# A change to a kernel

A Trainium2 kernel in Tile. Each change is traced through the code before it is run; then its result is given, and at the end why.

## The inputs

From the reference program:

~~~python
D_MODEL = 1024
BATCH = 1
SEQ = 256
DEPTH = 1
HEAD_DIM = 64
DIL_GROUPS = ((128, 1), (512, 4), (2048, 16))
A_HEADS_PER_GROUP = 4
A_HEADS = A_HEADS_PER_GROUP * len(DIL_GROUPS)
A_OUT = A_HEADS_PER_GROUP * HEAD_DIM
B_HEADS = 4
B_V_DIM = 2 * HEAD_DIM
B_OUT = B_HEADS * B_V_DIM
C_HEADS = 4
C_OUT = C_HEADS * HEAD_DIM
IDX_HEADS = 8
IDX_DIM = 64
TOPK_MAX = 256
D_FF = 2816
NUM_BUCKETS = 32
MAX_DISTANCE = 2048
BIAS_HEADS = A_HEADS + B_HEADS + C_HEADS
Q_BLOCK = 128
RMS_EPS = 1e-6
A_QKV_COLS = 3 * A_HEADS * HEAD_DIM
B_QK_COLS = 4 * B_HEADS * HEAD_DIM
B_V_COLS = B_HEADS * B_V_DIM
C_COLS = C_HEADS * HEAD_DIM + 2 * HEAD_DIM
IDX_COLS = IDX_HEADS * IDX_DIM + IDX_DIM + IDX_HEADS
GATE_COLS = 3 * D_MODEL
N_IN = A_QKV_COLS + B_QK_COLS + B_V_COLS + C_COLS + IDX_COLS + GATE_COLS
DEPTH_2 = 2
MEM_LEN = 256
MLA_HEADS = 8
MLA_NOPE = 64
MLA_ROPE = 32
MLA_V = 64
MLA_Q_RANK = 384
MLA_KV_RANK = 256
ROPE_BASE = 10000.0
NSA_HEADS = 8
NSA_KV_HEADS = 2
NSA_DH = 64
def setup_inputs(seed=0):
    out = dict(first_inputs(seed))
    for name, value in second_inputs(seed + 1).items():
        if name != "x":
            out[name + "_2"] = value
    return out
def setup_inputs(seed=0):
    import zlib
    import numpy as np
    out = dict(_drawn_inputs(seed))
    spreads = {}
    factors = {'diff_lambda': 6.145,
     'ffn2_norm': 3.001,
     'ln_in_g_2': 2.715,
     'ln_mem_g_2': 8.0,
     'ln_mem_b_2': 5.563,
     'mla_cq_g_2': 8.0,
     'mla_ckv_g_2': 8.0,
     'nsa_pe_k_2': 8.0,
     'nsa_w1_k_2': 3.304,
     'nsa_b1_k_2': 8.0,
     'nsa_w2_k_2': 3.446,
     'nsa_pe_v_2': 8.0,
     'nsa_b1_v_2': 8.0,
     'ffn_conv_b_2': 6.474}
    for name, (base, spread) in spreads.items():
        noise = np.random.default_rng([zlib.crc32(name.encode()), seed]).standard_normal(out[name].shape)
        drawn = base * np.exp(spread * noise) if base else spread * noise
        out[name] = __import__('jax').numpy.asarray(drawn.astype(out[name].dtype))
    for name, factor in factors.items():
        out[name] = (out[name] * factor).astype(out[name].dtype)
    return out
~~~

## The kernel

This version passes the check below. Parts that the changes do not touch are left out, as marked.

~~~python
import math
from contextlib import ExitStack
import numpy as np
import concourse.bacc as bacc
import concourse.bass as bass
import concourse.tile as tile
from concourse import bass_utils, mybir
F32 = mybir.dt.float32
F32R = mybir.dt.float32r
BF16 = mybir.dt.bfloat16
AF = mybir.ActivationFunctionType
ALU = mybir.AluOpType
AX = mybir.AxisListType.X
S = 256
D = 1024
DFF = 2816
NEG = -float(2.0 ** 100)
SENT = -3.0e38
ALPHA = 4.0 ** 0.25
DIL = ((128, 1), (512, 4), (2048, 16))
P = 128
NRAW, NSPLIT, NPT, CV = 2, 4, 4, 512
def cols(*rs):
    return np.concatenate([np.arange(a, b) for a, b in rs])
def weight_plan():
# ... lines 26 to 34 left out
    c0 = bv + 512
# ... lines 36 to 48 left out
    for l in range(2):
        L = str(l)
# ... lines 51 to 62 left out
    return plan
def pack_weight(inp, entry):
    src, layer, groups, kc = entry
    if isinstance(src, tuple):
# ... lines 67 to 84 left out
VEC = ["ffn1_norm", "mix_norm", "ffn2_norm", "ln_in_g_2", "ln_in_b_2", "ln_mem_g_2", "ln_mem_b_2"]
VEC_L = ["ln1_g_2", "ln1_b_2", "ln2_g_2", "ln2_b_2", "ln3_g_2", "ln3_b_2"]
def rel_bucket(dist):
    n = np.maximum(dist, 0)
    nf = np.maximum(n, 1).astype(np.float32)
    large = 16 + (np.log(nf / np.float32(16)) / np.float32(math.log(128)) * np.float32(16)).astype(np.int32)
    return np.where(n < 16, n, np.minimum(large, 31))
# ... lines 92 to 132 left out
def pack(inp):
    arrays, where = {}, {}
    arrays["x"] = inp["x"].reshape(2, P, D)
    arrays["mem"] = inp["mem_2"].reshape(2, P, D)
    for name, entry in weight_plan().items():
        arrays["w_" + name], where[name] = pack_weight(inp, entry)
    rows = [inp[v].reshape(D) for v in VEC]
    for l in range(2):
        rows += [inp[v][l] for v in VEC_L]
    arrays["vec"] = np.stack(rows)
    arrays["rel_bias"] = inp["rel_bias"]
    arrays["dlam"] = inp["diff_lambda"].reshape(1, 256)
    qk = inp["qk_gain"].reshape(6, 64).T
    arrays["qkg"] = np.concatenate([np.concatenate([qk, qk], axis=0), inp["diff_out_norm"].reshape(P, 1)], axis=1)
    lps = []
    for l in range(2):
        parts = [inp["mla_cq_g_2"][l].reshape(3, P).T, inp["mla_ckv_g_2"][l].reshape(2, P).T,
                 inp["nsa_b1_k_2"][l].reshape(P, 1), inp["nsa_b1_v_2"][l].reshape(P, 1)]
        for s in "kv":
            pe = inp["nsa_pe_" + s + "_2"][l].T
            parts.append(np.concatenate([pe, pe], axis=0))
        w2 = inp["nsa_w2_k_2"][l]
        parts += [w2, w2, inp["nsa_w2_v_2"][l]]
        cw = np.concatenate([inp["ffn_conv_w_2"][l], inp["ffn_conv_b_2"][l][None]], axis=0)
        parts.append(cw.reshape(4, 44, P).transpose(2, 0, 1).reshape(P, 176))
        lps.append(np.concatenate(parts, axis=1))
# ... lines 159 to 167 left out
class Kern:
    def __init__(self, tc, ctx, a, where):
        self.tc, self.nc, self.a, self.where = tc, tc.nc, a, where
        nc = self.nc
        pool = lambda n, b=1, **k: ctx.enter_context(tc.tile_pool(name=n, bufs=b, **k))
        self.cst = pool("cst")
        self.wp = pool("wp")
        self.act = pool("act")
        self.tmp = pool("tmp", 2)
        self.sm = pool("sm", 8)
        self.ps = pool("ps", 2, space=bass.MemoryType.PSUM)
        self.X = [self.act.tile([P, D], F32, name=f"X{t}") for t in range(2)]
        self.xT = [self.act.tile([P, 8, S], F32R, name="xT" + x) for x in "hl"]
        nc.sync.dma_start(self.X[0], a["x"][0])
        self.ident = self.const("ident", [P, P], F32)
        self.mhalf = self.cst.tile([P, 16], F32, name="mhalf")
        nc.vector.memset(self.mhalf, -0.5)
        self.deferred = []
        self.jobs = []
    def gain_first(self, wk):
        nc, v = self.nc, self.a["vec"]
        row = wk.tile([1, D], F32, name="row", bufs=1)
        nc.sync.dma_start(row, bass.AP(tensor=v.tensor, offset=v.offset, ap=[[0, 1], [1, D]]))
        ones = wk.tile([1, P], F32, name="ones", bufs=1)
        nc.vector.memset(ones, 1.0)
        g = [self.acc() for n in range(2)]
        for n in range(2):
            nc.tensor.matmul(g[n], ones, row[:, n * 512:n * 512 + 512], start=True, stop=True)
        return g
    def const(self, name, shape, dt, pool=None):
        t = (pool or self.cst).tile(shape, dt, name="c_" + name)
        self.nc.sync.dma_start(t, self.a["c_" + name])
        return t
    def acc(self, shape=(P, 512)):
        return self.ps.tile(list(shape), F32, name="acc", tag="acc", bufs=4)
    def mm(self, shape=(P, 512)):
        return self.ps.tile(list(shape), F32, name="mm", tag="mm", bufs=2)
    def tp(self, shape=(P, 512)):
        return self.ps.tile(list(shape), F32, name="tp", tag="tp", bufs=2)
    def small(self, n, name="sm"):
        return self.sm.tile([P, n], F32, name=name, tag=f"sm{n}")
    def later(self, f):
        if f is not None:
            self.deferred.append(f)
    def flush(self):
        fs, self.deferred = self.deferred, []
        for f in fs:
            f()
    def fill(self, n=1):
        for _ in range(n):
            if self.jobs:
                self.jobs.pop(0)()
# ... lines 220 to 222 left out
        live = []
        def stage(g):
            nonlocal done, used
            ok = next(g, None) is not None
            done += 1
            while used < len(fills) and used * total < done * len(fills):
                fills[used]()
                used += 1
            return ok
# ... lines 232 to 240 left out
    def piece(self, name, i, pool=None):
        nc = self.nc
        off, n, width = self.where[name][i]
        src = self.a["w_" + name]
        raw = self.wp.tile([P, 2048], F32, name="wraw", tag="wraw", bufs=NRAW)
        hi, lo = [(pool or self.wp).tile([P, 2048], F32R, name="w" + x, tag="w" + x, bufs=2 if pool else NSPLIT)
                  for x in ("hi", "lo")]
        cut = n // 2 if name == "ffn1_gu" and i < 2 else n
        for j in range(0, n, cut):
            nc.sync.dma_start(raw[:, j:j + cut],
                              bass.AP(tensor=src.tensor, offset=src.offset + off + j, ap=[[n, P], [1, cut]]))
        for j in range(0, n, CV):
            e = min(n, j + CV)
            self.split(hi[:, j:e], lo[:, j:e], raw[:, j:e])
        v = lambda z: z[:, :n].rearrange("p (c n) -> p c n", n=width)
        return v(hi), v(lo)
    def product(self, out, pairs, first=True, last=True):
        n = len(pairs)
        for i, (x, y) in enumerate(((0, 0), (0, 1), (1, 0))):
            for j, (L, R) in enumerate(pairs):
                self.nc.tensor.matmul(out, L[x], R[y], start=first and i == j == 0, stop=last and i == 2 and j == n - 1)
    def split(self, hi, lo, src):
        self.nc.scalar.activation(hi, src, AF.Copy)
        self.nc.vector.tensor_tensor(lo, src, hi, op=ALU.subtract)
    def gain(self, i):
        g = self.act.tile([P, D], F32, name="gain", tag="gain", bufs=2)
        v = self.a["vec"]
        self.nc.sync.dma_start(g, bass.AP(tensor=v.tensor, offset=v.offset + i * D, ap=[[0, P], [1, D]]))
        return g
    def power(self, src, scale, eps):
        n = src.shape[-1]
        v = self.small(n, "pv")
        self.nc.vector.tensor_scalar(v, src, scale, eps, op0=ALU.mult, op1=ALU.add)
        r = self.small(n, "pr")
        self.nc.gpsimd.tensor_tensor(r, v, self.mhalf[:, :n], op=ALU.pow)
        return r
    def rms_x(self, t, g):
        nc = self.nc
        xn = self.tmp.tile([P, D], F32, name="xn", tag="xn")
        ss = self.small(1, "ss")
        nc.scalar.activation(xn, self.X[t], AF.Square, accum_out=ss)
        r = self.power(ss, 1.0 / D, 1e-6)
        for j in range(2):
            sl = slice(j * 512, j * 512 + 512)
            nc.vector.scalar_tensor_tensor(xn[:, sl], self.X[t][:, sl], r, g[j], op0=ALU.mult, op1=ALU.mult)
        return xn
    def layer_norm(self, x, g, b):
        nc = self.nc
        st = self.sm.tile([P, 2, 6], F32, name="st", tag="st")
        for j in range(2):
            nc.vector.bn_stats(st[:, j], x[:, j * 512:j * 512 + 512])
        mv = self.small(2, "mv")
        nc.vector.bn_aggr(mv, st)
        r = self.power(mv[:, 1:2], 1.0, 1e-5)
        for j in range(2):
            sl = slice(j * 512, j * 512 + 512)
            nc.vector.scalar_tensor_tensor(x[:, sl], x[:, sl], mv[:, 0:1], g[:, sl], op0=ALU.subtract, op1=ALU.mult)
            nc.vector.scalar_tensor_tensor(x[:, sl], x[:, sl], r, b[:, sl], op0=ALU.mult, op1=ALU.add)
        return x
    def transpose(self, src, n):
        p = self.tp((P, n, P))
        for c in range(n):
            self.nc.tensor.transpose(p[:, c], src[:, c * P:(c + 1) * P], self.ident)
        return p
    def to_xT(self, t, src, dst=None):
        hi, lo = self.half(dst or self.xT, t)
        for j in range(2):
            p = self.transpose(src[:, j * 512:j * 512 + 512], 4)
            self.split(hi[:, j * 4:j * 4 + 4], lo[:, j * 4:j * 4 + 4], p)
    def half(self, xT, t):
        return [z[:, :, t * P:t * P + P] for z in xT]
    def hand_over(self, srcs, fills=1, both=False):
        self.to_xT(0, srcs[0])
        self.fill(fills)
        if both:
            self.to_xT(1, srcs[1])
        else:
            self.later(lambda: self.to_xT(1, srcs[1]))
    def units(self, name, xT, evac, groups=None, kp=2, outer="g"):
        info = self.where[name]
        ws = {}
        def unit(g, t):
            for gg in ([g] if outer == "g" else range(len(info) // kp)):
                if gg not in ws:
                    ws[gg] = [self.piece(name, gg * kp + k) for k in range(kp)]
            w = ws[g]
            width = info[g * kp][2]
            kc = info[g * kp][1] // width
            ps = self.mm()
            for k in range(kp):
                self.product(ps[:, :width], [([z[:, k * kc + c, t * P:t * P + P] for z in xT], [z[:, c] for z in w[k]])
                                             for c in range(kc)], k == 0, k == kp - 1)
            self.flush()
            self.later(evac(g, t, ps[:, :width]))
        gs = range(len(info) // kp) if groups is None else groups
        order = [(g, t) for g in gs for t in range(2)] if outer == "g" else [(g, t) for t in range(2) for g in gs]
        return [lambda g=g, t=t: unit(g, t) for g, t in order]
    def unitsT(self, name, xT, evac, groups=None):
        def unit(g):
            w = self.piece(name, g)
            ps = self.mm((P, 2, S))
            for f in range(2):
                self.product(ps[:, f], [([z[:, k, f * P:f * P + P] for z in w], [z[:, k] for z in xT]) for k in range(8)])
            self.flush()
            self.later(evac(g, ps))
        return [lambda g=g: unit(g) for g in (range(len(self.where[name])) if groups is None else groups)]
    def run(self, us):
        for u in us:
            u()
    def down_units(self, name, hT, accs, wk):
        pieces = {}
        def run(t, *chunks):
            for i in chunks:
                if i not in pieces:
                    pieces[i] = self.piece(name, i, wk)
            for i, n in [(i, n) for i in chunks for n in range(2)]:
                w = pieces[i]
                self.product(accs[t][n], [(hT(t, i, c), [z[:, c, n * 512:n * 512 + 512] for z in w]) for c in range(2)],
                             i == 0, i == 10)
        return run
    def swiglu(self, f, wk, norm, extra={}):
        nc = self.nc
        accs = [[self.acc() for n in range(2)] for t in range(2)]
        H, W = {}, {}
        def up(t, i):
            if i not in W:
                W[i] = [self.piece(f + "_gu", i * 2 + k) for k in range(2)]
            w = W[i]
            ps = self.mm()
            for k in range(2):
                self.product(ps, [([z[:, 4 * k + c, t * P:t * P + P] for z in self.xT], [z[:, c] for z in w[k]])
                                  for c in range(4)], k == 0, k == 1)
            self.flush()
            th = wk.tile([P, 256], F32, name="th", tag="th")
            nc.scalar.activation(th, ps[:, :256], AF.Tanh, scale=0.5)
            h1 = wk.tile([P, 256], F32, name="h1", tag="h1")
            nc.vector.scalar_tensor_tensor(h1, th, 1.0, ps[:, :256], op0=ALU.add, op1=ALU.mult)
            h2 = wk.tile([P, 256], F32, name="h2", tag="h2")
            nc.vector.tensor_tensor(h2, h1, ps[:, 256:], op=ALU.mult)
            def turn():
                p = self.transpose(h2, 2)
                hh, hl = H[t, i] = [wk.tile([P, 2, P], F32R, name="h" + x, tag=f"h{x}{t}", bufs=3) for x in "hl"]
                self.split(hh, hl, p)
            self.later(turn)
        dn = self.down_units(f + "_dn", lambda t, i, c: [z[:, c] for z in H[t, i]], accs, wk)
        def resid(t):
            for n in range(2):
                sl = slice(n * 512, n * 512 + 512)
                nc.vector.scalar_tensor_tensor(self.X[t][:, sl], accs[t][n], 0.25, self.X[t][:, sl],
                                               op0=ALU.mult, op1=ALU.add)
            return norm(t)
        for i in range(11):
            up(0, i)
            up(1, i)
            if i in extra:
                extra[i]()
            if i:
                dn(0, i - 1)
                if i < 10:
                    dn(1, i - 1)
        self.flush()
        dn(0, 10)
        r0 = resid(0)
        dn(1, 9, 10)
        return r0, resid(1)
    def softmax_rows(self, ps, n, p, sums):
        nc = self.nc
        nm = self.small(4, "nm")
        nc.vector.tensor_reduce(nm[:, :n], ps, axis=AX, op=ALU.max, negate=True)
        for h in range(n):
            nc.scalar.activation(p[:, h], ps[:, h], AF.Exp, bias=nm[:, h:h + 1], accum_out=sums[:, h:h + 1])
    def p_transposed(self, p, n, wk, on_act=False):
        nc = self.nc
        pt = wk.tile([P, 4, P], F32, name="pt", tag="pt", bufs=NPT)
        t = self.transpose(p, n)
        if on_act:
            nc.scalar.activation(pt[:, :n], t, AF.Copy)
        else:
            nc.vector.tensor_copy(pt[:, :n], t)
        return pt
    def qk_norm(self, ps, nh, wk):
        nc = self.nc
        q = wk.tile([P, 512], F32, name="qn", tag="w2k", bufs=4)
        w = q[:, :nh * 64].rearrange("p (h e) -> p h e", e=64)
        nc.scalar.activation(q[:, :nh * 64], ps, AF.Square)
        ss = self.small(8, "ss8")
        nc.vector.tensor_reduce(ss[:, :nh], w, axis=AX, op=ALU.add)
        r = self.power(ss[:, :nh], 1.0 / 64, 1e-6)
        nc.vector.tensor_tensor(w, ps.rearrange("p (h e) -> p h e", e=64), r[:, :, None].to_broadcast([P, nh, 64]),
                                op=ALU.mult)
        return q
    def bias_tables(self, wk):
        nc = self.nc
        rb = wk.tile([32, 20], F32, name="rb")
        nc.sync.dma_start(rb, self.a["rel_bias"])
        big = wk.tile([P, 8, 384], F32, name="big", tag="late")
        oh = big[:32, :4]
        nc.sync.dma_start(oh, self.a["c_onehot"])
        self.udram = self.tc.dram_tile([20, 384], F32, name="udram")
        for i, (lo, hi) in enumerate(((0, 4), (4, 8), (8, 12), (12, 20))):
            p = self.tp()
            nc.tensor.matmul(p[:hi - lo, :384], rb[:, lo:hi], oh[:, i], start=True, stop=True)
            u, n = big[:8, 4 + i % 2], big[:8, 6 + i % 2]
            nc.sync.dma_start(n[:hi - lo], self.a["c_uneg"][lo:hi])
            nc.vector.tensor_tensor(u[:hi - lo], p[:hi - lo, :384], n[:hi - lo], op=ALU.add)
            nc.sync.dma_start(self.udram[lo:hi], u[:hi - lo])
    def bias_load(self, wk, sets):
        nc = self.nc
        u = self.udram
        hi = wk.tile([P, 6, S], F32R, name="bhi", tag="bhi")
        lo = wk.tile([P, 6, S], F32R, name="blo", tag="blo")
        at = 0
        for first, step, n in sets:
            raw = self.tmp.tile([P, 4, S], F32, name="hraw", tag="xn")
# ... lines 455 to 459 left out
    def bias_mm(self, ps, b):
        nc = self.nc
        nc.tensor.matmul(ps, self.flip, b[0], start=True, stop=False)
        nc.tensor.matmul(ps, self.flip, b[1], start=False, stop=False)
    def mixer_setup(self, wk):
        nc, a = self.nc, self.a
        flip = self.const("flip", [P, P], F32, wk)
        self.flip = wk.tile([P, P], F32R, name="flipr")
        nc.vector.tensor_copy(self.flip, flip)
        self.causal = self.const("causal", [P, S], F32, wk)
        qkg = self.qkg = wk.tile([P, 7], F32, name="qkg")
# ... lines 471 to 473 left out
        dl = wk.tile([P, 512], F32, name="dl", tag="w2k", bufs=4)
# ... lines 475 to 479 left out
        de = wk.tile([P, 2], F32, name="de")
        nc.vector.tensor_reduce(de, dp, axis=AX, op=ALU.add)
        nc.scalar.activation(de, de, AF.Exp)
        nlam = self.nlam = wk.tile([P, 1], F32, name="nlam")
        nc.vector.tensor_tensor(nlam, de[:, 1:2], de[:, 0:1], op=ALU.subtract)
        nc.vector.tensor_scalar(nlam, nlam, -(0.8 - 0.6 * math.exp(0.0)), None, op0=ALU.add)
        self.bias_tables(wk)
    def mixer(self, wk, norm):
        nc, a = self.nc, self.a
        xT, qkg = self.xT, None
        cb = wk.tile([P, 8, S], F32, name="cb", tag="cb")
        widx = wk.tile([P, 2, 8], F32, name="widx")
        va = wk.tile([P, 2, 768], F32, name="va")
        vb = wk.tile([P, 2, 512], F32, name="vb")
        vc = wk.tile([P, 2, 64], F32, name="vc")
        oa = wk.tile([P, 2, 256], F32, name="oa")
        oc = wk.tile([P, 2, 256], F32, name="oc")
        th = wk.tile([P, 2, 2 * D], F32, name="th")
        selb = [wk.tile([P, S], BF16, name=f"selb{t}") for t in range(2)]
        def scaled(dst, src, c):
            nc.scalar.activation(dst, src, AF.Identity, scale=self.qkg[:, c:c + 1])
        def ev_idx(g_, t, ps):
            q = wk.tile([P, 512], F32, name="qi", tag="w2k", bufs=4)
            nc.scalar.activation(q, ps, AF.Copy)
            def turn():
                p = self.transpose(q, 4)
                nc.vector.tensor_copy(cb[:, 0:4, t * P:t * P + P], p)
            return turn
        def ev_c(g_, t, ps):
            q = self.qk_norm(ps[:, :320], 5, wk)
            dup = wk.tile([P, 4, 64], F32, name="dup", tag="dup")
# ... lines 511 to 514 left out
            def turn():
                p = self.tp((P, 4, P))
                for c in range(2):
                    nc.tensor.transpose(p[:, c], q[:, c * P:c * P + P], self.ident)
                    nc.tensor.transpose(p[:, 2 + c], dup[:, 2 * c:2 * c + 2], self.ident)
                sl = slice(t * P, t * P + P)
                scaled(cb[:, 5:7, sl], p[:, 0:2], 4)
                scaled(cb[:, 7, sl], p[:, 2], 5)
                nc.vector.tensor_copy(cb[:, 4, sl], p[:, 3])
            return turn
        def ev_aqk(g_, t, ps):
            q = self.qk_norm(ps, 8, wk)
            def turn():
                p = self.transpose(q, 4)
                sl = slice(t * P, t * P + P)
                nq = min(max(6 - 4 * g_, 0), 4)
                if nq:
                    scaled(qka[:, g_ * 4:g_ * 4 + nq, sl], p[:, :nq], 0)
                if nq < 4:
                    nc.vector.tensor_scalar(qka[:, g_ * 4 + nq:g_ * 4 + 4, sl], p[:, nq:], self.qkg[:, 1:2], None,
                                            op0=ALU.mult)
            return turn
        def ev_v(g_, t, ps):
            dst = (va[:, t, :512], va[:, t, 512:], vb[:, t])[g_]
            nc.scalar.activation(dst, ps, AF.Copy)
        def nk(t):
            return (256, 0) if t else (128, 128)
        def index(t):
            n, c0 = nk(t)
            nh = 512 // n
            w = wk.tile([P, S], F32, name="sc", tag="sc", bufs=2)[:, :n]
            for k0 in range(0, 4, nh):
# ... lines 547 to 552 left out
                for i in range(2):
                    r = wk.tile([P, 512], F32, name="rl", tag="w2k", bufs=4).rearrange("p (c k) -> p c k", k=n)
# ... lines 555 to 565 left out
        def attend_c(t, bias):
# ... lines 567 to 577 left out
            for i in range(2):
                p = wk.tile([P, 512], F32, name="pc", tag="w2k", bufs=4)
# ... lines 580 to 595 left out
        def attend_a(s0, t, bias):
# ... lines 597 to 610 left out
            for i in range(2):
                pr = self.tmp.tile([P, D], F32, name="pa", tag="xn")
# ... lines 613 to 644 left out
        qka = wk.tile([P, 12, S], F32, name="qka", tag="late")
# ... lines 646 to 652 left out
        bt = wk.tile([P, 8, S], F32, name="bt", tag="cb")
        def ev_bqk(g_, t, ps):
            q = self.qk_norm(ps, 8, wk)
            def turn():
                p = self.transpose(q, 4)
                scaled(bt[:, g_ * 4:g_ * 4 + 4, t * P:t * P + P], p, 2 + g_)
            return turn
        late = {}
        def ev_gate(g_, t, ps):
            i, n = divmod(g_, 2)
            dst = late["y"][:, t, n * 512:n * 512 + 512] if i == 2 else th[:, t, i * D + n * 512:i * D + n * 512 + 512]
            nc.scalar.activation(dst, ps, AF.Tanh, scale=0.5)
# ... lines 665 to 670 left out
        l = wk.tile([P, 3 * D], F32, name="late", tag="late")
        ob = l[:, :D].rearrange("p (t c) -> p t c", t=2)
        y = late["y"] = l[:, D:].rearrange("p (t c) -> p t c", t=2)
        def attend_b(h0, t, bias):
# ... lines 675 to 686 left out
            for i in range(2):
                p = wk.tile([P, 512], F32, name="pb", tag="w2k", bufs=4)
# ... lines 689 to 707 left out
        def turn_ac(t):
            hi, lo = self.half(xT, t)
            p = self.tp((P, 4, P))
            for c in range(2):
                nc.tensor.transpose(p[:, c], oa[:, t, c * P:c * P + P], self.ident)
                nc.tensor.transpose(p[:, 2 + c], oc[:, t, c * P:c * P + P], self.ident)
            self.split(hi[:, 0:4], lo[:, 0:4], p)
# ... lines 715 to 728 left out
        def turn_b(t):
            hi, lo = self.half(xT, t)
            sq = wk.tile([P, 512], F32, name="sq", tag="w2k", bufs=4)
# ... lines 732 to 737 left out
            def turn():
                p = self.transpose(ob[:, t], 4)
                g = self.qkg[:, 6:7]
                nc.scalar.activation(hi[:, 4:8], p, AF.Identity, scale=g)
                nc.vector.scalar_tensor_tensor(lo[:, 4:8], p, g, hi[:, 4:8], op0=ALU.mult, op1=ALU.subtract)
# ... lines 743 to 746 left out
        def branch_b(n, t):
            if n not in wb:
                wb[n] = self.piece("br_b", n)
            yy = y[:, t, n * 512:n * 512 + 512]
            ps = self.mm()
            self.product(ps, [([z[:, 4 + c, t * P:t * P + P] for z in xT], [z[:, c] for z in wb[n]]) for c in range(4)])
            self.flush()
            b = th[:, t, D + n * 512:D + n * 512 + 512]
            nc.vector.scalar_tensor_tensor(b, b, 1.0, ps, op0=ALU.add, op1=ALU.mult)
            nc.vector.tensor_tensor(yy, yy, b, op=ALU.add)
        for t in range(2):
            turn_ac(t)
        fills = [lambda n=n, t=t: branch_ac(n, t) for n in range(2) for t in range(2)]
        first = turn_b(0)
        fills.insert(1, first)
        self.weave([attend_b(0, 1, bias), attend_b(2, 1, bias)], fills)
        second = turn_b(1)
        branch_b(0, 0)
        branch_b(1, 0)
        second()
        res = []
        def ev(n, t, ps):
            xs = self.X[t][:, n * 512:n * 512 + 512]
            nc.vector.scalar_tensor_tensor(xs, ps, 0.5, xs, op0=ALU.mult, op1=ALU.add)
            if n == 1:
                res.append(norm(t))
        us = self.units("w_out", xT, ev)
        branch_b(0, 1)
        self.to_xT(0, y[:, 0])
        branch_b(1, 1)
        us[0]()
        self.to_xT(1, y[:, 1])
        self.run(us[1:])
        return res
    def out_norm(self, name, add, norm):
        res = []
        def ev(n, t, ps):
            add(t, n, ps, self.X[t][:, n * 512:n * 512 + 512])
            if n == 1:
                res.append(norm(t))
        self.run(self.units(name, self.xT, ev))
        return res
    def layer_params(self, l, wk):
        nc = self.nc
        lp = wk.tile([P, 263], F32, name="lp")
        nc.sync.dma_start(lp, self.a["lpar"][l][:, :263])
        self.cqg, self.ckvg, self.b1 = lp[:, 0:3], lp[:, 3:5], lp[:, 5:7]
        self.pe = lp[:, 7:71].rearrange("p (s h i) -> p s h i", s=2, h=2)
        self.w2k, self.w2v = lp[:, 71:199], lp[:, 199:263]
    def memory_units(self, l, memT, wk):
        nc = self.nc
        kv = self.kv[l] = self.tc.dram_tile([P, 8, 512], F32, name=f"kv{l}")
        def keep(i, ps):
            s = wk.tile([P, 512], F32, name="kvs", tag="kvs", bufs=2)
            nc.scalar.activation(s, ps, AF.Copy)
            nc.sync.dma_start(kv[:, i], s)
        us = self.unitsT(f"xk{l}", memT, lambda g, ps: keep(g, ps.rearrange("p f s -> p (f s)")))
        return us + self.units(f"xv{l}", memT, lambda g, t, ps: keep(4 + 2 * t + g, ps))
    def nsa_mla(self, l, wk, fills):
        nc, a = self.nc, self.a
        xT = self.xT
# ... lines 808 to 810 left out
        nqT = wk.tile([P, 4, S], F32, name="nqT")
        skT = [wk.tile([P, S], F32, name=f"skT{i}") for i in range(2)]
        sv = [wk.tile([P, 2, P], F32, name=f"sv{i}") for i in range(2)]
        cT = wk.tile([P, 2, 5, S], F32R, name="cT", tag="ct")
        cT = [cT[:, x] for x in range(2)]
        kr = wk.tile([P, 2, 32], F32, name="kr")
        gate = wk.tile([P, 2, 24], F32, name="gate")
        kc2 = wk.tile([P, 2, 2, 15, 16], F32, name="kc2", tag="kc")
        om = [self.tmp.tile([P, D], F32, name="om", tag="xn") for t in range(2)]
        def rotate(dst, src, t, nh):
            C = rope[:, t, None, 0:32].to_broadcast([P, nh, 32])
            m = wk.tile([P, 4, 32], F32, name="rot", tag="rot", bufs=2)[:, :nh]
            w = wk.tile([P, 4, 32], F32, name="rot2", tag="rot2", bufs=2)[:, :nh]
            nc.vector.tensor_tensor(w, src, C, op=ALU.mult)
            for i in range(2):
                sn = rope[:, t, None, 32 + i * 16:48 + i * 16].to_broadcast([P, nh, 16])
                nc.vector.tensor_tensor(m[:, :, i * 16:i * 16 + 16], src[:, :, 16 - i * 16:32 - i * 16], sn, op=ALU.mult)
            nc.vector.tensor_tensor(dst, w, m, op=ALU.add)
        def latent(t, ps, n, g, c0):
            q = wk.tile([P, 512], F32, name="lat", tag="w2k", bufs=4)
# ... lines 831 to 834 left out
            def turn():
                p = self.transpose(q, n)
                for c in range(n):
                    hi, lo = [z[:, c0 + c, t * P:t * P + P] for z in cT]
                    nc.scalar.activation(hi, p[:, c], AF.Identity, scale=g[:, c:c + 1])
                    nc.vector.scalar_tensor_tensor(lo, p[:, c], g[:, c:c + 1], hi, op0=ALU.mult, op1=ALU.subtract)
            return turn
        def ev_tok(g, t, ps):
            if g == 0:
                nc.scalar.activation(sv[0][:, t], ps[:, 384:512], AF.Copy)
                return latent(t, ps[:, :384], 3, self.cqg, 0)
            turn = latent(t, ps[:, :256], 2, self.ckvg, 3)
            nc.scalar.activation(sv[1][:, t], ps[:, 288:416], AF.Copy)
            nc.scalar.activation(gate[:, t], ps[:, 416:440], AF.Tanh, scale=0.5)
            rotate(kr[:, t:t + 1], ps[:, None, 256:288], t, 1)
            nc.vector.tensor_scalar(gate[:, t], gate[:, t], 0.5, 0.5, op0=ALU.mult, op1=ALU.add)
            return turn
# ... lines 852 to 866 left out
        def ev_uq(g, t, ps):
            if t == 0:
                qT[g] = wk.tile([96, 4, S], F32, name="qT", tag="qT")
            q = wk.tile([P, 4, 96], F32, name="q96", tag="q96", bufs=3)
# ... lines 871 to 873 left out
            def turn():
                p = self.tp((96, 4, P))
                for h in range(4):
                    nc.tensor.transpose(p[:, h], q[:, h], self.ident)
                nc.scalar.activation(qT[g][:, :, t * P:t * P + P], p, AF.Copy, scale=96 ** -0.5)
            return turn
        wkv = []
        def ukv(g, t):
# ... lines 882 to 884 left out
            if t == 0:
                kT[g] = wk.tile([96, 4, S], F32, name="kT", tag="kT")
                vm[g] = wk.tile([P, 2, 4, 64], F32, name="vm", tag="vm")
# ... lines 888 to 891 left out
            k = wk.tile([P, 4, 96], F32, name="k96", tag="q96", bufs=3)
# ... lines 893 to 896 left out
            def turn():
                p = self.tp((96, 4, P))
                for h in range(4):
                    nc.tensor.transpose(p[:, h], k[:, h], self.ident)
                nc.vector.tensor_copy(kT[g][:, :, t * P:t * P + P], p)
            self.later(turn)
        def pv(o, pt, nh, n, v):
            for h in range(nh):
                for k in range(n // P):
                    nc.tensor.matmul(o[:, h], pt[:, h * (n // P) + k], v(k, h), start=k == 0, stop=k == n // P - 1)
        def attend_mla(g, t, h0):
# ... lines 908 to 913 left out
            p = wk.tile([P, 512], F32, name="pm", tag="w2k", bufs=4)
# ... lines 915 to 926 left out
        def weigh(t, o, f, r0, nh, first):
            dst = om[t][:, 512:].rearrange("p (g r e) -> p g r e", g=2, e=64)[:, :, r0:r0 + nh]
            fb = f[:, :, :, None].to_broadcast([P, 2, nh, 64])
            if first:
                nc.vector.tensor_tensor(dst, o, fb, op=ALU.mult)
            else:
                m = wk.tile([P, 512], F32, name="wo", tag="w2k", bufs=4)
                m = m[:, :nh * P].rearrange("p (g r e) -> p g r e", g=2, e=64)
                nc.vector.tensor_tensor(m, o, fb, op=ALU.mult)
                nc.gpsimd.tensor_tensor(dst, dst, m, op=ALU.add)
        def gates(t, b, r0, nh):
            return gate[:, t].rearrange("p (g r b) -> p b g r", g=2, b=3)[:, b, :, r0:r0 + nh]
        def attend_nsa(t, r0, b):
# ... lines 940 to 953 left out
            for i in range(2):
                p = wk.tile([P, 512], F32, name="pm", tag="w2k", bufs=4)
# ... lines 956 to 968 left out
        def compress():
            hid = wk.tile([P, 2, 2, 16], F32, name="hid")
            tmp = wk.tile([P, 2, 2, 16], F32, name="hidt")
            raw = wk.tile([32, 2, P], F32, name="hraw")
            nc.vector.memset(hid, 0.0)
            for s in range(2):
                w1 = self.wp.tile([P, 2048], F32, name="w1", tag="wraw", bufs=NRAW)
# ... lines 976 to 994 left out
            kcmp = wk.tile([P, 2, 16], F32, name="kcmp")
            nc.vector.tensor_copy(kcmp, ps)
            rep = wk.tile([P, 2, 4, 16], F32, name="rep")
# ... lines 998 to 1001 left out
            vbd = wk.tile([P, 8, 64], F32, name="vbd", tag="kc")
# ... lines 1003 to 1005 left out
        def attend_cmp(t):
# ... lines 1007 to 1015 left out
            p = wk.tile([P, 8, 16], F32, name="pcm", tag="pcm", bufs=2)
# ... lines 1017 to 1041 left out
        half = len(fills) // 2
# ... lines 1043 to 1051 left out
    def memory_attend(self, l, wk, fills):
        nc, xT = self.nc, self.xT
        kv = wk.tile([P, 8, 512], F32, name="kv")
# ... lines 1055 to 1057 left out
        qT = wk.tile([P, 8, S], F32, name="xqT")
        us = self.unitsT(f"xq{l}", xT, lambda g, ps: nc.scalar.activation(qT[:, 2 * g:2 * g + 2], ps, AF.Copy,
                                                                          scale=0.0625) and None)
        def attend(h0, t):
# ... lines 1062 to 1066 left out
            p = wk.tile([P, 2, S], F32, name="px", tag="w2k", bufs=4)
# ... lines 1068 to 1086 left out
    def conv_ffn(self, l, cw, wk, norm):
        nc, xT = self.nc, self.xT
        accs = [[self.acc() for n in range(2)] for t in range(2)]
        H = {}
        def ev(j, ps):
            us = [wk.tile([P, S], F32, name=n, tag=n) for n in ("ug", "ua")]
            for f, u in ((1, us[0]), (0, us[1])):
                c = 22 * f + j
                nc.scalar.activation(u, ps[:, f], AF.Identity, scale=cw[:, 2, c:c + 1], bias=cw[:, 3, c:c + 1])
            for f, u in ((1, us[0]), (0, us[1])):
                c = 22 * f + j
                for d in (1, 2):
                    nc.vector.scalar_tensor_tensor(u[:, d:], ps[:, f, :S - d], cw[:, 2 - d, c:c + 1], u[:, d:],
                                                   op0=ALU.mult, op1=ALU.add)
            ug, ua = us
            th = wk.tile([P, S], F32, name="th", tag="th")
            nc.scalar.activation(th, ug, AF.Tanh, scale=0.5)
            nc.vector.scalar_tensor_tensor(ug, th, 1.0, ug, op0=ALU.add, op1=ALU.mult)
            nc.gpsimd.tensor_tensor(ua, ua, ug, op=ALU.mult)
            hh, hl = H[j] = [wk.tile([P, S], F32R, name="h" + x, tag="h" + x, bufs=6) for x in "hl"]
            nc.scalar.activation(hh, ua, AF.Copy)
            nc.gpsimd.tensor_tensor(hl, ua, hh, op=ALU.subtract)
        dn = self.down_units(f"dn{l}", lambda t, i, c: [z[:, t * P:t * P + P] for z in H[2 * i + c]], accs, wk)
        def resid(t):
            for n in range(2):
                xs = self.X[t][:, n * 512:n * 512 + 512]
                nc.vector.scalar_tensor_tensor(xs, xs, ALPHA, accs[t][n], op0=ALU.mult, op1=ALU.add)
            return norm(t)
        turned = [self.tp((P, 2, S)) for j in range(2)]
        def ev_x(g_, t, ps):
            u = wk.tile([P, 512], F32, name="ux", tag="ux")
            nc.scalar.activation(u, ps, AF.Copy)
            def turn():
                for j in range(2):
                    for f in range(2):
                        c = (2 * f + j) * P
                        nc.tensor.transpose(turned[j][:, f, t * P:t * P + P], u[:, c:c + P], self.ident)
                    if t == 1:
                        ev(j, turned[j])
            return turn
        up = self.unitsT(f"up{l}", xT, lambda g, ps: ev(g + 2, ps))
        self.run(self.units(f"ux{l}", xT, ev_x))
        for i in range(1, 11):
            up[2 * i - 2]()
            up[2 * i - 1]()
            if i > 1:
                dn(0, i - 2)
                dn(1, i - 2)
        dn(0, 9, 10)
        r0 = resid(0)
        dn(1, 9, 10)
        return r0, resid(1)
def deep(nc):
    return lambda t, n, ps, xs: nc.vector.scalar_tensor_tensor(xs, xs, ALPHA, ps, op0=ALU.mult, op1=ALU.add)
def program(tc, a, where, out, upto=99):
    nc = tc.nc
    with ExitStack() as ctx:
        K = Kern(tc, ctx, a, where)
        def rms(i):
            g = K.gain(i).rearrange("p (n w) -> n p w", n=2)
            return lambda t: K.rms_x(t, g)
        def ln(i):
            g, b = K.gain(i), K.gain(i + 1)
            return lambda t: K.layer_norm(K.X[t], g, b)
        def stop(n):
            if upto == n:
                K.flush()
                for t in range(2):
                    nc.sync.dma_start(out[t], K.X[t])
            return upto <= n
        with tc.tile_pool(name="f1", bufs=2) as wk:
            g = K.gain_first(wk)
            nc.sync.dma_start(K.X[1], a["x"][1])
            K.hand_over([K.rms_x(t, g) for t in range(2)])
            K.hand_over(K.swiglu("ffn1", wk, rms(1)))
        K.identb = K.const("identb", [P, P], BF16)
        if stop(1):
            return
        with tc.tile_pool(name="mx", bufs=1) as wk:
            K.hand_over(K.mixer(wk, rms(2)))
        if stop(2):
            return
        b2 = ctx.enter_context(tc.tile_pool(name="b2", bufs=1))
        K.rope = K.const("rope", [P, 2, 64], F32, b2)
        K.misc = K.const("misc", [P, 10], F32, b2)
        K.alibi = K.const("alibi", [P, 8, S], BF16, b2)
        K.alicmp = K.const("alicmp", [P, 2, 8, 16], BF16, b2)
        K.maskb = K.const("maskb", [P, S], BF16, b2)
        K.kv = {}
        memT = [b2.tile([P, 8, S], F32R, name="mT" + x) for x in "hl"]
        with tc.tile_pool(name="f2", bufs=2) as wk:
            g, b = K.gain(5), K.gain(6)
            extra = {}
            for t in range(2):
                m = K.tmp.tile([P, D], F32, name="mem", tag="xn")
                nc.sync.dma_start(m, a["mem"][t])
                extra[2 * t + 1] = lambda m=m: K.layer_norm(m, g, b)
                extra[2 * t + 2] = lambda t=t, m=m: K.to_xT(t, m, memT)
            mem = [K.memory_units(l, memT, b2) for l in range(2)]
            K.jobs = mem[0]
            if upto == 3:
                K.swiglu("ffn2", wk, lambda t: None, extra)
                stop(3)
                return
            K.hand_over(K.swiglu("ffn2", wk, ln(3), extra))
        if stop(4):
            return
        for l in range(2):
            with tc.tile_pool(name=f"nm{l}", bufs=1) as w:
                keep = 0 if l == 0 else 1
                fills = K.jobs[:len(K.jobs) - keep]
                K.jobs = K.jobs[len(fills):] or mem[1]
                om = K.nsa_mla(l, w, fills)
                K.to_xT(0, om[0])
                K.later(lambda: K.to_xT(1, om[1]))
                K.hand_over(K.out_norm(f"out{l}", deep(nc), ln(7 + 6 * l)), both=True)
            if stop(5 + 3 * l):
                return
            with tc.tile_pool(name=f"xa{l}", bufs=1) as w:
                K.memory_attend(l, w, [])
                K.hand_over(K.out_norm(f"xo{l}", deep(nc), ln(9 + 6 * l)))
            if stop(6 + 3 * l):
                return
            with tc.tile_pool(name=f"ff{l}", bufs=2) as w:
                cw = w.tile([P, 4, 44], F32, name="cw", bufs=1)
                nc.sync.dma_start(cw, a["lpar"][l][:, 263:439])
                nc.vector.tensor_scalar(cw[:, :, :22], cw[:, :, :22], 0.5, None, op0=ALU.mult)
                if l == 0:
                    K.hand_over(K.conv_ffn(l, cw, w, ln(11)))
                else:
                    norm = ln(17)
                    def last(t):
                        norm(t)
                        nc.sync.dma_start(out[t], K.X[t])
                    K.conv_ffn(l, cw, w, last)
            if l == 0 and stop(7):
                return
def build(arrays, where, upto=99):
    nc = bacc.Bacc("TRN2", target_bir_lowering=False, num_devices=1)
    a = {k: nc.dram_tensor(k, v.shape, mybir.dt.from_np(v.dtype), kind="ExternalInput").ap() for k, v in arrays.items()}
    out = nc.dram_tensor("out", (2, P, D), F32, kind="ExternalOutput").ap()
    with tile.TileContext(nc) as tc:
        program(tc, a, where, out, upto)
    return nc
def kernel(**inputs):
    inp = {k: np.asarray(v) for k, v in inputs.items()}
    arrays, where = pack(inp)
    nc = build(arrays, where)
    res = bass_utils.run_bass_kernel_spmd(nc, [arrays], core_ids=[0])
    return res.results[0]["out"].reshape(1, S, D)
~~~

## The check

Each version is built for the chip and then run in the instruction-level simulator with its race detector on. The run must end, and the outputs must be finite and agree with the reference within bounds. A version can fail by a data race, a semaphore race, a deadlock, NaN or inf, wrong values, a read of memory that it has not written, or a refusal by the build. The simulator fills memory that was never written with NaN and refuses most reads of bytes that still belong to an earlier tile. Tile gives a tile its slot at its first write; tiles of one tag take their slots in the order in which the code first writes them, while other ready work may be reordered; a deadlock over slots is found when the kernel is built.

## Change 1, to the kernel above

~~~diff
--- before.py
+++ after.py
@@ -140,6 +140,7 @@
     for l in range(2):
         rows += [inp[v][l] for v in VEC_L]
     arrays["vec"] = np.stack(rows)
+    arrays["gcol"] = np.concatenate([inp[v].reshape(8, P).T for v in ("ffn1_norm", "ffn2_norm")], axis=1)
     arrays["rel_bias"] = inp["rel_bias"]
     arrays["dlam"] = inp["diff_lambda"].reshape(1, 256)
     qk = inp["qk_gain"].reshape(6, 64).T
@@ -179,24 +180,16 @@
         self.X = [self.act.tile([P, D], F32, name=f"X{t}") for t in range(2)]
         self.xT = [self.act.tile([P, 8, S], F32R, name="xT" + x) for x in "hl"]
         nc.sync.dma_start(self.X[0], a["x"][0])
-        self.ident = self.const("ident", [P, P], F32)
+        self.ident = self.const("ident", [P, P], F32, queue=nc.scalar)
+        self.gcol = self.cst.tile([P, 16], F32, name="gcol")
+        nc.scalar.dma_start(self.gcol, a["gcol"])
         self.mhalf = self.cst.tile([P, 16], F32, name="mhalf")
         nc.vector.memset(self.mhalf, -0.5)
         self.deferred = []
         self.jobs = []
-    def gain_first(self, wk):
-        nc, v = self.nc, self.a["vec"]
-        row = wk.tile([1, D], F32, name="row", bufs=1)
-        nc.sync.dma_start(row, bass.AP(tensor=v.tensor, offset=v.offset, ap=[[0, 1], [1, D]]))
-        ones = wk.tile([1, P], F32, name="ones", bufs=1)
-        nc.vector.memset(ones, 1.0)
-        g = [self.acc() for n in range(2)]
-        for n in range(2):
-            nc.tensor.matmul(g[n], ones, row[:, n * 512:n * 512 + 512], start=True, stop=True)
-        return g
-    def const(self, name, shape, dt, pool=None):
+    def const(self, name, shape, dt, pool=None, queue=None):
         t = (pool or self.cst).tile(shape, dt, name="c_" + name)
-        self.nc.sync.dma_start(t, self.a["c_" + name])
+        (queue or self.nc.sync).dma_start(t, self.a["c_" + name])
         return t
     def acc(self, shape=(P, 512)):
         return self.ps.tile(list(shape), F32, name="acc", tag="acc", bufs=4)
@@ -284,7 +277,7 @@
             sl = slice(j * 512, j * 512 + 512)
             nc.vector.scalar_tensor_tensor(xn[:, sl], self.X[t][:, sl], r, g[j], op0=ALU.mult, op1=ALU.mult)
         return xn
-    def layer_norm(self, x, g, b):
+    def layer_norm(self, x, g, b, store=None):
         nc = self.nc
         st = self.sm.tile([P, 2, 6], F32, name="st", tag="st")
         for j in range(2):
@@ -296,6 +289,8 @@
             sl = slice(j * 512, j * 512 + 512)
             nc.vector.scalar_tensor_tensor(x[:, sl], x[:, sl], mv[:, 0:1], g[:, sl], op0=ALU.subtract, op1=ALU.mult)
             nc.vector.scalar_tensor_tensor(x[:, sl], x[:, sl], r, b[:, sl], op0=ALU.mult, op1=ALU.add)
+            if store is not None:
+                (nc.scalar if j else nc.sync).dma_start(store[:, sl], x[:, sl])
         return x
     def transpose(self, src, n):
         p = self.tp((P, n, P))
@@ -307,6 +302,26 @@
         for j in range(2):
             p = self.transpose(src[:, j * 512:j * 512 + 512], 4)
             self.split(hi[:, j * 4:j * 4 + 4], lo[:, j * 4:j * 4 + 4], p)
+    def x_to_xT(self, t, c0):
+        nc = self.nc
+        hi, lo = self.half(self.xT, t)
+        for j in range(2):
+            p = self.transpose(self.X[t][:, j * 512:j * 512 + 512], 4)
+            for c in range(4):
+                k = 4 * j + c
+                g = self.gcol[:, c0 + k:c0 + k + 1]
+                nc.scalar.activation(hi[:, k], p[:, c], AF.Identity, scale=g)
+                nc.vector.scalar_tensor_tensor(lo[:, k], p[:, c], g, hi[:, k], op0=ALU.mult, op1=ALU.subtract)
+    def row_scales(self, t, wk):
+        nc = self.nc
+        sq = wk.tile([P, D], F32, name="sq", bufs=1)
+        ss = self.small(1, "ss")
+        self.tc.keep_in_program_order(nc.scalar.activation(sq, self.X[t], AF.Square, accum_out=ss))
+        r = self.power(ss, 1.0 / D, 1e-6)
+        rs = self.sm.tile([P, 2], F32, name="rs", tag="rs", bufs=2)
+        nc.vector.tensor_scalar(rs[:, 0:1], r, 0.5, None, op0=ALU.mult)
+        nc.vector.tensor_tensor(rs[:, 1:2], r, r, op=ALU.mult)
+        return rs
     def half(self, xT, t):
         return [z[:, :, t * P:t * P + P] for z in xT]
     def hand_over(self, srcs, fills=1, both=False):
@@ -349,17 +364,18 @@
             u()
     def down_units(self, name, hT, accs, wk):
         pieces = {}
-        def run(t, *chunks):
+        def run(t, *chunks, ns=(0, 1)):
             for i in chunks:
                 if i not in pieces:
                     pieces[i] = self.piece(name, i, wk)
-            for i, n in [(i, n) for i in chunks for n in range(2)]:
+            for i, n in [(i, n) for i in chunks for n in ns]:
                 w = pieces[i]
                 self.product(accs[t][n], [(hT(t, i, c), [z[:, c, n * 512:n * 512 + 512] for z in w]) for c in range(2)],
                              i == 0, i == 10)
         return run
-    def swiglu(self, f, wk, norm, extra={}):
-        nc = self.nc
+    def swiglu(self, f, wk, norm, c0, extra={}):
+        nc = self.nc
+        rs = {}
         accs = [[self.acc() for n in range(2)] for t in range(2)]
         H, W = {}, {}
         def up(t, i):
@@ -368,15 +384,34 @@
             w = W[i]
             ps = self.mm()
             for k in range(2):
-                self.product(ps, [([z[:, 4 * k + c, t * P:t * P + P] for z in self.xT], [z[:, c] for z in w[k]])
-                                  for c in range(4)], k == 0, k == 1)
+                part(ps, w, t, k)
             self.flush()
+            gate(t, i, ps)
+        def part(ps, w, t, k):
+            self.product(ps, [([z[:, 4 * k + c, t * P:t * P + P] for z in self.xT], [z[:, c] for z in w[k]])
+                              for c in range(4)], k == 0, k == 1)
+        def first():
+            W[0] = w = [None, None]
+            pss = [self.mm() for t in range(2)]
+            self.x_to_xT(0, c0)
+            for k in range(2):
+                w[k] = self.piece(f + "_gu", k)
+                for t in range(2):
+                    if k == 0 and t == 1:
+                        self.x_to_xT(1, c0)
+                    part(pss[t], w, t, k)
+                if k == 0:
+                    for t in range(2):
+                        rs[t] = self.row_scales(t, wk)
+            for t in range(2):
+                gate(t, 0, pss[t])
+        def gate(t, i, ps):
             th = wk.tile([P, 256], F32, name="th", tag="th")
-            nc.scalar.activation(th, ps[:, :256], AF.Tanh, scale=0.5)
+            nc.scalar.activation(th, ps[:, :256], AF.Tanh, scale=rs[t][:, 0:1])
             h1 = wk.tile([P, 256], F32, name="h1", tag="h1")
             nc.vector.scalar_tensor_tensor(h1, th, 1.0, ps[:, :256], op0=ALU.add, op1=ALU.mult)
             h2 = wk.tile([P, 256], F32, name="h2", tag="h2")
-            nc.vector.tensor_tensor(h2, h1, ps[:, 256:], op=ALU.mult)
+            nc.vector.scalar_tensor_tensor(h2, h1, rs[t][:, 1:2], ps[:, 256:], op0=ALU.mult, op1=ALU.mult)
             def turn():
                 p = self.transpose(h2, 2)
                 hh, hl = H[t, i] = [wk.tile([P, 2, P], F32R, name="h" + x, tag=f"h{x}{t}", bufs=3) for x in "hl"]
@@ -390,8 +425,11 @@
                                                op0=ALU.mult, op1=ALU.add)
             return norm(t)
         for i in range(11):
-            up(0, i)
-            up(1, i)
+            if i:
+                up(0, i)
+                up(1, i)
+            else:
+                first()
             if i in extra:
                 extra[i]()
             if i:
@@ -484,7 +522,7 @@
         nc.vector.tensor_tensor(nlam, de[:, 1:2], de[:, 0:1], op=ALU.subtract)
         nc.vector.tensor_scalar(nlam, nlam, -(0.8 - 0.6 * math.exp(0.0)), None, op0=ALU.add)
         self.bias_tables(wk)
-    def mixer(self, wk, norm):
+    def mixer(self, wk):
         nc, a = self.nc, self.a
         xT, qkg = self.xT, None
         cb = wk.tile([P, 8, S], F32, name="cb", tag="cb")
@@ -764,12 +802,9 @@
         branch_b(0, 0)
         branch_b(1, 0)
         second()
-        res = []
         def ev(n, t, ps):
             xs = self.X[t][:, n * 512:n * 512 + 512]
             nc.vector.scalar_tensor_tensor(xs, ps, 0.5, xs, op0=ALU.mult, op1=ALU.add)
-            if n == 1:
-                res.append(norm(t))
         us = self.units("w_out", xT, ev)
         branch_b(0, 1)
         self.to_xT(0, y[:, 0])
@@ -777,7 +812,6 @@
         us[0]()
         self.to_xT(1, y[:, 1])
         self.run(us[1:])
-        return res
     def out_norm(self, name, add, norm):
         res = []
         def ev(n, t, ps):
@@ -1134,7 +1168,8 @@
                 dn(1, i - 2)
         dn(0, 9, 10)
         r0 = resid(0)
-        dn(1, 9, 10)
+        for n in range(2):
+            dn(1, 9, 10, ns=(n,))
         return r0, resid(1)
 def deep(nc):
     return lambda t, n, ps, xs: nc.vector.scalar_tensor_tensor(xs, xs, ALPHA, ps, op0=ALU.mult, op1=ALU.add)
@@ -1155,15 +1190,16 @@
                     nc.sync.dma_start(out[t], K.X[t])
             return upto <= n
         with tc.tile_pool(name="f1", bufs=2) as wk:
-            g = K.gain_first(wk)
             nc.sync.dma_start(K.X[1], a["x"][1])
-            K.hand_over([K.rms_x(t, g) for t in range(2)])
-            K.hand_over(K.swiglu("ffn1", wk, rms(1)))
-        K.identb = K.const("identb", [P, P], BF16)
+            norm = []
+            def late():
+                norm.append(rms(1))
+                K.identb = K.const("identb", [P, P], BF16)
+            K.hand_over(K.swiglu("ffn1", wk, lambda t: norm[0](t), 0, {5: late}))
         if stop(1):
             return
         with tc.tile_pool(name="mx", bufs=1) as wk:
-            K.hand_over(K.mixer(wk, rms(2)))
+            K.mixer(wk)
         if stop(2):
             return
         b2 = ctx.enter_context(tc.tile_pool(name="b2", bufs=1))
@@ -1185,10 +1221,10 @@
             mem = [K.memory_units(l, memT, b2) for l in range(2)]
             K.jobs = mem[0]
             if upto == 3:
-                K.swiglu("ffn2", wk, lambda t: None, extra)
+                K.swiglu("ffn2", wk, lambda t: None, 8, extra)
                 stop(3)
                 return
-            K.hand_over(K.swiglu("ffn2", wk, ln(3), extra))
+            K.hand_over(K.swiglu("ffn2", wk, ln(3), 8, extra))
         if stop(4):
             return
         for l in range(2):
@@ -1214,10 +1250,9 @@
                 if l == 0:
                     K.hand_over(K.conv_ffn(l, cw, w, ln(11)))
                 else:
-                    norm = ln(17)
+                    gl, bl = K.gain(17), K.gain(18)
                     def last(t):
-                        norm(t)
-                        nc.sync.dma_start(out[t], K.X[t])
+                        K.layer_norm(K.X[t], gl, bl, store=out[t])
                     K.conv_ffn(l, cw, w, last)
             if l == 0 and stop(7):
                 return
~~~

### Trace

**Step 1. Inventory.**
- `pack`: new array `gcol`, [128,16], from `ffn1_norm` and `ffn2_norm`.
- `Kern.__init__`: `ident` is loaded on the Scalar queue; new tile `gcol` in `cst`. `gain_first` goes, with its `row`, `ones` and two `acc` tiles. `const` gains `queue`.
- `layer_norm`: optional `store` DMA per 512-column half.
- New `x_to_xT` (tag `tp`, buffer `xT`) and `row_scales` (new `sq` in `wk`, tag `sm1`, new tag `rs` with 2 slots).
- `down_units`: `ns` argument.
- `swiglu`: `c0`, `first`, `part`, `gate`. `first` holds two `mm` tiles at once.
- `mixer`: no `norm`, no `res`.
- `conv_ffn`: the last two chunks for t=1 run column half by column half.
- `program`: `late` at i=5, no handover after the mixer, stores inside the final norm.

**Step 2. `gcol` layout.** `inp[v].reshape(8, P).T` puts element k·128+p at [p,k]. In `x_to_xT`, `p[:, c]` of half j is the transpose of X columns (4j+c)·128 onward, so `k = 4 * j + c` names the same chunk. j=0,c=0 uses column c0; j=1,c=3 uses c0+7. With c0=0 that is ffn1, with c0=8 ffn2, ending at column 15 of 16. The concatenated transposes may be column-major in numpy; `qkg` is built the same way and lines 159 to 167, which may normalise it, are left out. Nothing printed shows `gcol` treated differently from `qkg`.

**Step 3. The algebra.** Formerly xT held x·r·g. Now it holds x·g, so `ps` is the old value divided by r. Tanh needs 0.5·r·ps: `rs[:,0:1]` is r·0.5. h2 was (th+1)·gate·up and now needs r²: `rs[:,1:2]` is `r*r`, applied in the fused multiply. The residual factor 0.25 is unchanged. r belongs to a token, and tokens are the partitions of `ps` in block t, so a [P,1] scalar fits. The high/low split has relative error, so an unnormalised row loses no accuracy.

**Step 4. Operand legality.** `lo[:, k]` takes `p[:, c]` from PSUM and `hi[:, k]` from SBUF: one PSUM tensor input. `h2` takes h1 from SBUF and `ps[:, 256:]` from PSUM: also one. `rs[:,1:2]` multiplies two SBUF columns starting at partition 0. The Pool `pow` touches only SBUF. The Scalar-queue DMAs are plain copies, and the Trainium skill lists ACT as an HWDGE issuer. No refusal follows from these operands.

**Step 5. PSUM slots in `first`.** `mm` has 2 slots; `pss` takes both, written first by `part(pss[0],w,0,0)` and `part(pss[1],w,1,0)`. Could a third `mm` be needed before either is freed? Between them come only `x_to_xT` (tag `tp`), `piece` and `row_scales` (SBUF). The gates then read both, and the next `mm` is in `up(0,1)`. Each tile has its own bank, so the interleaved groups do not clear each other's bits: start occurs at k=0, first pair, and stop at k=1, last pair, for each.
`x_to_xT` uses two `tp` tiles per t, four in all over two slots; each is freed by its activation and subtraction reads. The count with `acc` 4, `mm` 2 and `tp` 2 stays eight banks.

**Step 6. Deferred turns.** `first` does not flush. Is anything pending on entry? In ffn1 nothing is deferred. After the mixer, each unit flushes and then calls `self.later(evac(...))`; the new `ev` returns None, and `later` ignores None. So the list is empty.
Within `first` both gates defer a turn. `up(0,1)` flushes both after its product: h2 for t=0 and t=1 occupies two slots in a pool with bufs=2, and the third h2 is written in `gate(0,1)`, after both turns in code order. H[0,0] and H[1,0] therefore exist before `dn(0,0)` in trip 1. Middle trip 5: `up(0,5)` turns (1,4), `up(1,5)` turns (0,5), `late` runs, then `dn(0,4)`, `dn(1,4)`. Last: after trip 10, `flush` turns (1,10), then `dn(0,10)` and `dn(1,9,10)`. Per t, three H slots still suffice.

**Step 7. xT reuse.** In ffn2 `x_to_xT(0)` overwrites xT, last read by the `w_out` products, and reads X, last written by the mixer's `ev`. Both are tile accesses that Tile records, so waits are generated. `row_scales` reads X before `resid` writes it, also recorded.

**Step 8. `row_scales` slots and ordering.** `sq` has one slot; the first is never read after its Square, so the second waits only for that write. `rs` has two slots: both live through all 11 trips; ffn2's pair takes them after ffn1's final gates. `sm1` has 8.
`keep_in_program_order` receives the activation. Nothing printed defines it. Suspicion: in ffn2 the `ln(3)` gain loads come earlier in the code, yet need slots held by gains 5 and 6 until the extras. If ordering bound every engine, the Square would wait on them. The Square itself depends on X, `sq` and `ss`, and the gain loads sit on the sync queue; no printed line ties them together. This remains an unknown of the builder, not a demonstrated cycle.

**Step 9. Gain tiles.** Order was 1,2,5,6,3,4 and is now 1,5,6,3,4. Gain 1 is first written at trip 5 and read by `norm[0](t)` in `resid`, after `late`. Gains 3 and 4 wait for the extras' layer norms at trips 1 and 3, which do not need 3 or 4; these run while up and down products proceed. The final norm holds 17 and 18, and the vector stack has 7+12=19 rows.

**Step 10. `late` and removed blocks.** `identb` is now loaded at trip 5, before the mixer, in `cst`. Its wait follows from tile access. `gain_first` has no other caller. `rms_x` keeps one use with the rearranged gain. Whether left-out mixer lines name `norm` or `res` cannot be seen; the printed uses are gone together.

**Step 11. Tail.** `dn(1, 9, 10, ns=(0,))` then `ns=(1,)`: pieces 9 and 10 are cached from `dn(0, 9, 10)`, two slots. Each bank sees chunk 9 then 10 with stop at 10, and start was at chunk 0 earlier. Stores write columns 0–511 on sync and 512–1023 on Scalar, each after both updates of that half; X is not rewritten. All of `out` is covered.

**Step 12. Space.** f1 trades 4096+512 bytes for 4096. f2 gains 4096: wp 81920, act 32768, tmp 8192, cst 896, sm about 1850, b2 about 26176, wk 32768+6144+12288+4096=55296, in all about 207100 of about 212800 bytes. That leaves about 5.6 KiB. The mixer phase grows only by `gcol` (64 bytes) and `rs` (tens of bytes); its total depends on left-out lines and cannot be formed.

**Step 13. Weighing.** No fault was followed to a failure. The riskiest new access is xT filled from unnormalised X with r applied later, closed by `scale=rs[t][:, 0:1]` and `rs[t][:, 1:2]`. Residual doubt lies in `keep_in_program_order` and the small growth in the mixer phase. The forecast is that the version should pass.

Verdict before the run: it passes the check (chance of passing: 85 in 100).

### Result

The version passed the check.

## Why change 1 passed

A near version deadlocked:

~~~text
DeadlockException: Deadlock detected!
Tile gain_4320 (needed by I-4321, InstDMACopy from kernel.py::261) is waiting for a slot of tag 'gain' (without tag= or offset=, a tile's tag is its name) of pool 'act' (bufs=2); all of that tag's slots are held by gain_4310, gain_4318.
Tile sq_4416 (needed by I-4418, InstActivation from kernel.py::319) is waiting for a slot of tag 'xn' of pool 'tmp' (bufs=2); all of that tag's slots are held by mem_4312, mem_4314.
Tile mm_4508 (needed by I-4509, InstMatmult from kernel.py::254) is waiting for a slot of tag 'mm' (without tag= or offset=, a tile's tag is its name) of pool 'ps' (bufs=2); all of that tag's slots are held by mm_4326, mm_4327.
[cut]
~~~

From that version to this one:

~~~diff
--- before.py
+++ after.py
@@ -313,9 +313,9 @@
                 nc.scalar.activation(hi[:, k], p[:, c], AF.Identity, scale=g)
                 nc.vector.scalar_tensor_tensor(lo[:, k], p[:, c], g, hi[:, k], op0=ALU.mult, op1=ALU.subtract)
-    def row_scales(self, t):
-        nc = self.nc
-        sq = self.tmp.tile([P, D], F32, name="sq", tag="xn")
+    def row_scales(self, t, wk):
+        nc = self.nc
+        sq = wk.tile([P, D], F32, name="sq", bufs=1)
         ss = self.small(1, "ss")
-        nc.scalar.activation(sq, self.X[t], AF.Square, accum_out=ss)
+        self.tc.keep_in_program_order(nc.scalar.activation(sq, self.X[t], AF.Square, accum_out=ss))
         r = self.power(ss, 1.0 / D, 1e-6)
         rs = self.sm.tile([P, 2], F32, name="rs", tag="rs", bufs=2)
@@ -403,5 +403,5 @@
                 if k == 0:
                     for t in range(2):
-                        rs[t] = self.row_scales(t)
+                        rs[t] = self.row_scales(t, wk)
             for t in range(2):
                 gate(t, 0, pss[t])
~~~

The weak place is the scratch tile of `row_scales` in ffn2. There `m = K.tmp.tile([P, D], F32, name="mem", tag="xn")` is written for both t before `swiglu` starts, so both `xn` slots are held until the `extra` calls of trips 1 to 4 normalise and transpose them. Those trips come after `gate(0, 0, pss[0])`, which needs `rs[t][:, 0:1]`, hence the Square.

The near version took `sq` from `self.tmp` with `tag="xn"`. Its message shows the slots waited for, not the whole ring: `sq_4416` waits for `xn`, held by `mem_4312` and `mem_4314`; `mm_4508` waits for `mm`, held by `mm_4326` and `mm_4327`, likely the two `pss` tiles whose gates need `rs`; `gain_4320` waits on `gain_4310`, numbered just before the `mem` tiles and so likely the memory norms' `K.gain(6)`, and on `gain_4318`, numbered after them and so likely the first gain of `ln(3)`. The rest of the extras stands behind the blocked trip by tag order (the `sm1` tiles of their layer norms come after `ss`, which the Square first writes), so nothing more frees.

This version writes `sq = wk.tile([P, D], F32, name="sq", bufs=1)`: a slot of its own, held only by the earlier Square, which nothing later reads. The rule, from the message and the code: a tile must not wait for a slot whose holders are released only by work behind it. `keep_in_program_order` also differs; its share is not shown, and neither edit was run alone.

On a chip. No chip run of this version is shown, and a pass in the simulator leaves that open.

The trace in hindsight. Step 8 decided it: `sq` has one slot and its second write waits only for the first Square. The trace did not notice that `xn` is full of `mem` tiles at that point, so the danger avoided went unnamed. In step 9, "do not need 3 or 4" holds for the extras, but it missed that part of their work waits behind `first`, by tag order.

Step 9's "Order was 1,2,5,6,3,4 and is now 1,5,6,3,4" is right as far as `ln(3)`: `rms(2)` is dropped, and gains 7, 8, 9 and onward follow in both versions.

The pass settles the doubts about `keep_in_program_order` building, `gcol` layout and space. Steps 2, 10 and 12 touched left-out lines. Step 12's f2 sum was formed although parts of the setup are not printed.

To carry over. When a change adds a scratch tile under a shared tag, list which tiles hold that tag's slots at that point and check that their last readers do not stand behind the new tile's own result.
